# A change to a kernel

A Trainium2 kernel in raw Bass. Each change is traced through the code before it is run; then its result is given, and at the end why.

## The inputs

From the reference program:

~~~python
D_MODEL = 2048
BATCH = 1
SEQ = 512
DEPTH = 1
W_CONV = D_MODEL // 2
CONV_GROUPS = 8
W_MLSTM = D_MODEL - W_CONV
N_HEADS_M = 4
HEAD_DIM_M = W_MLSTM // N_HEADS_M
CONV_WIDTH = 3
CHUNK = 64
D_FF = 5632
LN_EPS = 1e-5
HEAD_NORM_EPS = 1e-6
N_IN = 3 * W_CONV + 4 * W_MLSTM + 2 * N_HEADS_M
kernel_name = "hybrid_shortconv_mlstm_convffn_deepnorm"
_drawn_inputs = setup_inputs
def setup_inputs(seed: int = 0) -> dict:
    key = jax.random.key(seed)
    ks = jax.random.split(key, 16)
    beta = (8 * DEPTH) ** -0.25
    nrm = jax.random.normal
    x = nrm(ks[0], (BATCH, SEQ, D_MODEL), jnp.float32)
    col_scale = jnp.ones((N_IN,), jnp.float32)
    col_scale = col_scale.at[2 * W_CONV:3 * W_CONV].set(beta)
    col_scale = col_scale.at[3 * W_CONV + 2 * W_MLSTM:3 * W_CONV + 3 * W_MLSTM].set(beta)
    w_in = nrm(ks[1], (DEPTH, D_MODEL, N_IN), jnp.float32) * (D_MODEL ** -0.5) * col_scale
    b_i = 0.1 * nrm(ks[2], (DEPTH, N_HEADS_M), jnp.float32)
    b_f = jnp.linspace(3.0, 6.0, N_HEADS_M, dtype=jnp.float32) + 0.1 * nrm(ks[3], (DEPTH, N_HEADS_M), jnp.float32)
    b_gates = jnp.concatenate([b_i, b_f], axis=-1)
    w_sc_conv = nrm(ks[4], (DEPTH, CONV_WIDTH, W_CONV), jnp.float32) * (CONV_WIDTH ** -0.5)
    mh_gain = 1.0 + 0.02 * nrm(ks[5], (DEPTH, W_MLSTM), jnp.float32)
    w_out = nrm(ks[6], (DEPTH, D_MODEL, D_MODEL), jnp.float32) * (D_MODEL ** -0.5) * beta
    ln1_g = 1.0 + 0.02 * nrm(ks[7], (DEPTH, D_MODEL), jnp.float32)
    ln1_b = 0.02 * nrm(ks[8], (DEPTH, D_MODEL), jnp.float32)
    w_up = nrm(ks[9], (DEPTH, D_MODEL, 2 * D_FF), jnp.float32) * (D_MODEL ** -0.5)
    w_ffn_conv = nrm(ks[10], (DEPTH, CONV_WIDTH, 2 * D_FF), jnp.float32) * (CONV_WIDTH ** -0.5)
    b_ffn_conv = 0.02 * nrm(ks[11], (DEPTH, 2 * D_FF), jnp.float32)
    w_down = nrm(ks[12], (DEPTH, D_FF, D_MODEL), jnp.float32) * (D_FF ** -0.5) * beta
    ln2_g = 1.0 + 0.02 * nrm(ks[13], (DEPTH, D_MODEL), jnp.float32)
    ln2_b = 0.02 * nrm(ks[14], (DEPTH, D_MODEL), jnp.float32)
    return {"x": x, "w_in": w_in, "b_gates": b_gates, "w_sc_conv": w_sc_conv,
            "mh_gain": mh_gain, "w_out": w_out, "ln1_g": ln1_g, "ln1_b": ln1_b,
            "w_up": w_up, "w_ffn_conv": w_ffn_conv, "b_ffn_conv": b_ffn_conv,
            "w_down": w_down, "ln2_g": ln2_g, "ln2_b": ln2_b}
def setup_inputs(seed=0):
    import zlib
    import numpy as np
    out = dict(_drawn_inputs(seed))
    spreads = {}
    factors = {'mh_gain': 21.367,
     'ln1_g': 2.709,
     'ln1_b': 2.721,
     'b_ffn_conv': 6.774,
     'ln2_g': 7.7,
     'ln2_b': 7.74}
    for name, (base, spread) in spreads.items():
        noise = np.random.default_rng([zlib.crc32(name.encode()), seed]).standard_normal(out[name].shape)
        drawn = base * np.exp(spread * noise) if base else spread * noise
        out[name] = __import__('jax').numpy.asarray(drawn.astype(out[name].dtype))
    for name, factor in factors.items():
        out[name] = (out[name] * factor).astype(out[name].dtype)
    return out
~~~

## The kernel

This version passes the check below. Parts that the changes do not touch are left out, as marked.

~~~python
from contextlib import ExitStack
import concourse.bass as bass
from concourse import mybir
F32 = mybir.dt.float32
F32R = mybir.dt.float32r
ALU = mybir.AluOpType
ACT = mybir.ActivationFunctionType
P = 128
SEQ, D, W_CONV, W_ML, D_FF = 512, 2048, 1024, 1024, 5632
HEADS = 4
HD = W_ML // HEADS
TW = 2048
KD = D // P
NS = SEQ // P
ALPHA = 2.0 ** 0.25
LN_EPS, HEAD_EPS = 1e-5, 1e-6
Q_SCALE = float(HD) ** -0.5
RAW, SPLIT = 3, 2
FCH = 4
GROUPS = D_FF // P // FCH
BODY = 3 * FCH
MIX = [("gates",)]
for _pair in range(HEADS // 2):
    MIX += [("v", _pair, q) for q in range(4)] + [("o", _pair, q) for q in range(4)]
    MIX += [("qk", 2 * _pair + s, j) for s in range(2) for j in range(4)]
MIX += [("conv", c, j) for c in range(W_CONV // P) for j in range(3)]
N_MIX = len(MIX)
N_OUT = 2 * KD
OUT0 = N_MIX
FF0 = N_MIX + N_OUT
CONV0 = MIX.index(("conv", 0, 0))
CONV_PEELED = 2
CONV_LOOP0 = CONV0 + 3 * CONV_PEELED
CONV_TURNS = (W_CONV // P - CONV_PEELED) // 2
assert CONV_LOOP0 % RAW == 0 and FF0 % RAW == 2 and BODY % 6 == 0
LAST_QK = {MIX.index(("qk", h, 3)): h for h in range(HEADS)}
B_O, B_S, B_V = 0, 2, 4
SC_AT = [0, 512, 896, 1152]
SC_W = [SEQ - P * j for j in range(NS)]
SC_ALL = sum(SC_W)
Y_CONV = 4096
G_X0, G_X1, G_T1, G_T2 = Y_CONV, Y_CONV + 768, Y_CONV + 1536, Y_CONV + 2048
HN_AT = Y_CONV + 1792
SC_BUF = Y_CONV + 4096 - SC_ALL
def build(nc, x_t, x_rows, w_mix, w_out, w_up, w_down, b_gates, conv_w, gain, ln1_cols, ffn_conv,
          ln1_rows, ln2_rows, ident_in, head_rows_in, causal_in, out):
    ctx = ExitStack()
    with ctx:
        def sb(name, shape, dt=F32, scope=ctx):
            return scope.enter_context(nc.sbuf_tensor(name, shape, dt))
        def sem(name):
            return ctx.enter_context(nc.semaphore(name))
        raw = sb("raw", [P, RAW, TW])
        w_hi = sb("w_hi", [P, SPLIT, TW], F32R)
        w_lo = sb("w_lo", [P, SPLIT, TW], F32R)
# ... lines 56 to 58 left out
        ident = sb("ident", [P, P])
        causal = sb("causal", [P, P])
        head_rows = sb("head_rows", [HEADS, HEADS, P])
        bg = sb("bg", [HEADS, 2])
        cw = sb("cw", [P, 8, 3])
        gain_c = sb("gain_c", [P, 8])
        ln1_c = sb("ln1_c", [P, 2, KD])
        fc = sb("fc", [P, 2 * D_FF // P * 4])
        gate_cols = sb("gate_cols", [P, 2, NS, HEADS])
        den = sb("den", [P, 4, NS])
        bstat = sb("bstat", [P, NS, 4, 6])
        mv = sb("mv", [P, NS, 2])
        std = sb("std", [P, NS])
        rstd = sb("rstd", [P, NS])
        eps = sb("eps", [P, 2])
        uc = sb("uc", [P, 2 + SEQ])
        ut = sb("ut", [P, SEQ])
        ux = sb("ux", [P, SEQ])
# ... lines 77 to 91 left out
            ln_rows = sb("ln_rows", [P, 2, D], F32, stage)
        ps = ctx.enter_context(nc.psum_tensor("ps", [P, 8, 512], F32))
        g_x0, g_x1 = (stream[0:HEADS, g:g + 768] for g in (G_X0, G_X1))
        g_t1, g_t2 = (stream[0:HEADS, g:g + 512] for g in (G_T1, G_T2))
# ... lines 96 to 99 left out
        x_raw = stream[:, :].rearrange("p (k t) -> p k t", k=KD)
        rows = stream[:, :].rearrange("p (c n) -> p c n", c=NS)
        consts_in = sem("consts_in")
        x_in = [sem(f"x_in{i}") for i in range(4)]
        raw_in = [sem(f"raw_in{i}") for i in range(RAW)]
        res_in = [sem(f"res_in{i}") for i in range(2)]
        ln1_in = sem("ln1_in")
        ln2_in = sem("ln2_in")
        x_hi, x_lo = sem("x_hi"), sem("x_lo")
        tile_hi, tile_lo, tile_done = sem("tile_hi"), sem("tile_lo"), sem("tile_done")
        pads = sem("pads")
        gate_dve, gate_act = sem("gate_dve"), sem("gate_act")
        gates_ready, gate_turned, gate_cols_ready = sem("gates_ready"), sem("gate_turned"), sem("gate_cols_ready")
        vp_hi, vp_lo, o_sig = sem("vp_hi"), sem("vp_lo"), sem("o_sig")
# ... lines 114 to 116 left out
        pv_done, norm_step, head_read = sem("pv_done"), sem("norm_step"), sem("head_read")
# ... lines 118 to 121 left out
        z_ready, ln_step, ln_var, ln_std, zn_ready = sem("z_ready"), sem("ln_step"), sem("ln_var"), sem("ln_std"), sem("zn_ready")
# ... lines 123 to 125 left out
        rstd_step = sem("rstd_step")
        pool_step, res_ready = sem("pool_step"), sem("res_ready")
        ff_step, ff_conv, silu_done, prod_ready = sem("ff_step"), sem("ff_conv"), sem("silu_done"), sem("prod_ready")
        h_h, h_l, down_done, down_free = sem("h_h"), sem("h_l"), sem("down_done"), sem("down_free")
        gained, out_ready, stored = sem("gained"), sem("out_ready"), sem("stored")
        def x1_piece(m):
            return x1_full[:, m % 8 // 2, m % 2 * 256:m % 2 * 256 + 256]
        def wait_x1_lo(eng, m):
            if m < KD or m % 2 == 0:
                eng.wait_ge(x1_lo_pool, m + 1 if m < KD else KD + (m - KD) // 2 + 1)
            else:
                eng.wait_ge(x1_lo_dve, (m - KD) // 2 + 1)
# ... lines 138 to 150 left out
        def _(sp):
            def load(src, n, s):
                if not (isinstance(n, int) and n < RAW):
                    sp.wait_ge(tile_lo, n - RAW + 1)
                sp.dma_start(raw[:, s % RAW, :], src).then_inc(raw_in[s % RAW], 16)
            def load_x(i):
                sp.dma_start(x_raw[:, 4 * i:4 * i + 4, :], x_t[4 * i:4 * i + 4].rearrange("k p t -> p k t")
                             ).then_inc(x_in[i], 16)
            load_x(0)
            load(w_mix[0], 0, 0)
            load_x(1)
            for dst, src in ((ident[:, :], ident_in), (causal[:, :], causal_in), (bg[:, :], b_gates),
                             (head_rows[:, :, :], head_rows_in), (cw[:, :, :], conv_w), (gain_c[:, :], gain),
                             (ln1_c[:, :, :], ln1_cols), (fc[:, :], ffn_conv)):
                sp.dma_start(dst, src).then_inc(consts_in, 16)
            load_x(2)
            load_x(3)
            for n in range(1, CONV_LOOP0):
                load(w_mix[n], n, n)
            with sp.Fori(0, CONV_TURNS) as i:
                for j in range(6):
# ... lines 172 to 178 left out
            def group(i, last):
                for j in range(7 if last else 8):
                    src = w_up[8 * i + 1 + j] if last else w_up[bass.ds(i * 8 + (1 + j), 1)].rearrange("o p n -> (o p) n")
                    load(src, i * BODY + (FF0 + 1 + j), j)
                for j in range(4):
                    at = (7 if last else 8) + j
                    src = w_down[4 * i + j] if last else w_down[bass.ds(i * 4 + j, 1)].rearrange("o p n -> (o p) n")
                    load(src, i * BODY + (FF0 + 1 + at), at)
# ... lines 187 to 190 left out
            for r in range(2):
                sp.dma_start(ln_rows[:, r, :], ln2_rows[r].partition_broadcast(P)).then_inc(ln2_in, 16)
            for c in range(NS):
                sp.wait_ge(out_ready, c + 1)
                sp.dma_start(out[c * P:(c + 1) * P, :], rows[:, c, :]).then_inc(stored, 16)
            sp.wait_ge(stored, 16 * NS)
        @block.gpsimd
        def _(pool):
            pool.memset(v_hi[:, :, :, HD:HD + 2].bitcast(F32), 1.0).then_inc(pads, 1)
            pool.memset(uc[:, 0:2], 0.0).then_inc(pads, 1)
            pool.memset(v_lo[:, :, :, HD:HD + 2].bitcast(F32), 0.0).then_inc(pads, 1)
            pool.memset(eps[:, 0:1], HEAD_EPS).then_inc(pads, 1)
            pool.memset(eps[:, 1:2], LN_EPS).then_inc(pads, 1)
            pool.wait_ge(y_turned, 8)
            pool.dma_start(rows[:, 0:2, :], x_rows[0:2].rearrange("c p n -> p c n")).then_inc(res_in[0], 16)
            pool.wait_ge(yc_l, 8)
            pool.dma_start(rows[:, 2:4, :], x_rows[2:4].rearrange("c p n -> p c n")).then_inc(res_in[1], 16)
            pool.wait_ge(tile_done, FF0)
            for r in range(2):
                pool.dma_start(ln_rows[:, r, :], ln1_rows[r].partition_broadcast(P)).then_inc(ln1_in, 16)
            for m in [*range(KD), *range(KD, 2 * KD, 2)]:
                pool.wait_ge(x1_h, m + 1)
                pool.tensor_tensor(act_lo[:, m // KD, m % KD, :], x1_piece(m), act_hi[:, m // KD, m % KD, :].bitcast(F32),
                                   ALU.subtract).then_inc(x1_lo_pool, 1)
            pool.wait_ge(ln1_in, 32)
            pool.tensor_scalar(ln_rows[:, :, :], ln_rows[:, :, :], ALPHA, None, ALU.mult).then_inc(pool_step, 1)
            pool.wait_ge(x1_turned, KD)
            pool.wait_ge(pool_step, 1)
            for c in range(NS):
                pool.tensor_tensor(rows[:, c, :], rows[:, c, :], ln_rows[:, 0, :], ALU.mult).then_inc(pool_step, 1)
                pool.wait_ge(pool_step, c + 2)
                pool.tensor_tensor(rows[:, c, :], rows[:, c, :], ln_rows[:, 1, :], ALU.add).then_inc(res_ready, 1)
            for c in range(NS):
                pool.wait_ge(gained, c + 1)
                pool.tensor_tensor(rows[:, c, :], rows[:, c, :], ln_rows[:, 1, :], ALU.add).then_inc(out_ready, 1)
        @block.scalar
        def _(act):
            def split(n, s, third):
                act.wait_ge(raw_in[s % RAW], third * 16 + 16)
                if not (isinstance(n, int) and n < SPLIT):
                    act.wait_ge(tile_done, n - SPLIT + 1)
                act.activation(w_hi[:, s % SPLIT, :], raw[:, s % RAW, :], ACT.Copy).then_inc(tile_hi, 1)
            def split_x(k):
                if k % 4 == 0:
                    act.wait_ge(x_in[k // 4], 16)
                act.activation(act_hi[:, :, k, :], x_raw[:, k, :].rearrange("p (a t) -> p a t", a=2),
                               ACT.Copy).then_inc(x_hi, 1)
            def mix_work(n):
                kind = MIX[n]
                h = LAST_QK.get(n)
                if n == 0:
                    act.wait_ge(gate_dve, 5)
                    act.activation(g_x1[:, 256:768], g_x1[:, 256:768], ACT.Exp, scale=-1.0).then_inc(gate_act, 1)
                    act.wait_ge(gate_act, 1)
                    act.activation(g_x1[:, 256:768], g_x1[:, 256:768], ACT.Ln, bias=1.0).then_inc(gate_act, 1)
                if n == 5:
                    act.wait_ge(gate_dve, 28)
                    act.activation(g_t2, g_t2, ACT.Exp, scale=-1.0).then_inc(gate_act, 1)
                if kind[0] == "v" and kind[2] == 3:
                    act.wait_ge(tile_done, n + 1)
                    if kind[1]:
# ... lines 252 to 261 left out
                    act.wait_ge(tile_done, n + 1)
                    act.wait_ge(scores_done, NS * kind[1]) if kind[1] else None
                    act.activation(qk_hi[:, kind[2], :], ps[:, B_V + kind[2], :], ACT.Copy).then_inc(qk_h, 1)
                if h is not None:
                    act.wait_ge(decay_arg, h + 1)
                    act.activation(sc, sc, ACT.Exp, scale=-1.0).then_inc(decay_exp, 1)
                if n - 1 in LAST_QK:
# ... lines 269 to 282 left out
            def turn_y(m):
                act.wait_ge(y_turned, m + 1)
                act.activation(ym_hi[:, m, :], ps[:, m % 4, :], ACT.Copy, scale=gain_c[:, m:m + 1]).then_inc(ym_h, 1)
            act.wait_ge(x_in[0], 16)
            for k in range(4):
                split_x(k)
            split(0, 0, 0)
            for k in range(4, KD):
                split_x(k)
            split(1, 1, 0)
            act.wait_ge(consts_in, 16 * 8)
            act.wait_ge(pads, 5)
            for n in range(CONV_LOOP0):
                split(n + 2, n + 2, (n + 2) // 3)
                if n >= CONV0:
                    if n - 1 in LAST_QK or n - 2 in LAST_QK:
                        mix_work(n)
# ... lines 300 to 312 left out
            def ln_sqrt(done, first, last):
                act.wait_ge(ln_var, done)
                act.activation(std[:, first:last], mv[:, first:last, 1], ACT.Sqrt, bias=eps[:, 1:2]).then_inc(ln_std, 1)
# ... lines 316 to 352 left out
            def group(i, last):
                for j in range(BODY - last):
                    if not (last and j >= BODY - 3):
                        s = j + 2
                        split(i * BODY + (FF0 + 1 + s), s, i * 4 + (FF0 + 1 + s) // 3)
                    if j < 7 and j % 2 == 0:
                        hidden(i, j // 2)
            split(FF0 + 2, FF0 + 2, (FF0 + 2) // 3)
            with act.Fori(0, GROUPS - 1) as i:
                group(i, False)
            group(GROUPS - 1, True)
            for c in range(NS):
                ln_sqrt(3 + c, c, c + 1)
        @block.vector
        def _(dve):
            def split(n, s):
                dve.wait_ge(tile_hi, n + 1)
                dve.tensor_tensor(w_lo[:, s % SPLIT, :], raw[:, s % RAW, :], w_hi[:, s % SPLIT, :].bitcast(F32),
                                  ALU.subtract).then_inc(tile_lo, 1)
            def split_x(k):
                dve.wait_ge(x_hi, k + 1)
                dve.tensor_tensor(act_lo[:, :, k, :], x_raw[:, k, :].rearrange("p (a t) -> p a t", a=2),
                                  act_hi[:, :, k, :].bitcast(F32), ALU.subtract).then_inc(x_lo, 1)
            def doubling(first, last, op, count):
                for s in range(first, last):
                    src, dst = (g_x0, g_x1) if s % 2 == 0 else (g_x1, g_x0)
                    dve.wait_ge(gate_dve, count + s - first)
                    dve.tensor_tensor(dst[:, 256:768], src[:, 256:768], src[:, 256 - 2 ** s:768 - 2 ** s],
                                      op).then_inc(gate_dve, 1)
            def gates_a():
                dve.wait_ge(consts_in, 16 * 8)
                dve.wait_ge(tile_done, 1)
                dve.tensor_scalar(g_t1, ps[0:HEADS, 0, :], bg[:, 0:1], None, ALU.add).then_inc(gate_dve, 1)
                dve.tensor_copy(g_t2, ps[32:32 + HEADS, 0, :]).then_inc(gate_dve, 1)
                dve.memset(g_x0[:, 0:256], 0.0)
                dve.memset(g_x1[:, 0:256], 0.0).then_inc(gate_dve, 1)
                dve.wait_ge(gate_dve, 2)
                dve.tensor_scalar(g_t2, g_t2, bg[:, 1:2], None, ALU.add).then_inc(gate_dve, 1)
                dve.wait_ge(gate_dve, 4)
                dve.scalar_tensor_tensor(g_x1[:, 256:768], g_t2, -1.0, g_t2, ALU.mult, ALU.max).then_inc(gate_dve, 1)
# ... lines 393 to 435 left out
            def mix_work(n):
                kind = MIX[n]
                if n - 1 in LAST_QK:
                    h = LAST_QK[n - 1]
                    dve.wait_ge(decay_ready, h + 1)
                    for j in range(NS):
                        dve.wait_ge(scores_done, NS * h + j + 1)
                        s = sc[:, SC_AT[j]:SC_AT[j] + SC_W[j]]
                        dve.scalar_tensor_tensor(s, ps[:, B_S + j % 2, 0:SC_W[j]], Q_SCALE, s, ALU.mult,
                                                 ALU.mult).then_inc(p_raw, 1)
                if n == 0:
                    gates_a()
                if kind[0] == "v" and kind[2] == 3:
                    for c in range(NS):
                        dve.wait_ge(vp_hi, NS * kind[1] + c + 1)
                        dve.tensor_tensor(v_lo[:, c, :, 0:HD], ps[:, B_V + c, :].rearrange("p (h e) -> p h e", h=2),
                                          v_hi[:, c, :, 0:HD].bitcast(F32), ALU.subtract).then_inc(vp_lo, 1)
                if n == 7:
                    dve.wait_ge(gate_turned, 1)
                    dve.tensor_copy(gate_cols[:, :, :, :], ps[:, B_V, 0:32].rearrange("p (a c h) -> p a c h", a=2, c=NS)
                                    ).then_inc(gate_cols_ready, 1)
                    dve.wait_ge(gate_cols_ready, 1)
                if kind[0] == "qk":
                    dve.wait_ge(qk_h, 4 * kind[1] + kind[2] + 1)
                    dve.tensor_tensor(qk_lo[:, kind[2], :], ps[:, B_V + kind[2], :],
                                      qk_hi[:, kind[2], :].bitcast(F32), ALU.subtract).then_inc(qk_l, 1)
                h = LAST_QK.get(n)
                if h is not None:
                    dve.wait_ge(g_spread, h + 1)
                    if h:
                        dve.wait_ge(p_h, h)
                    for j in range(NS):
                        last = dve.tensor_scalar(sc[:, SC_AT[j]:SC_AT[j] + SC_W[j]], ps[:, B_S, P * j:SEQ],
                                                 gate_cols[:, 0, j, h:h + 1], 0.0, ALU.subtract, ALU.max)
                    last.then_inc(decay_arg, 1)
            def mix_work_b(n):
                h = LAST_QK.get(n)
                if n == 0:
                    gates_b()
                if n == 1:
                    doubling(0, 5, ALU.add, 6)
                if n == 2:
                    doubling(5, 9, ALU.add, 11)
                    gates_mid()
                if n == 3:
                    doubling(0, 9, ALU.max, 18)
                if n == 5:
                    dve.wait_ge(gate_dve, 27)
                    dve.tensor_tensor(g_t2, g_t2, g_x1[:, 256:768], ALU.add).then_inc(gate_dve, 1)
                    dve.wait_ge(gate_act, 3)
# ... lines 486 to 516 left out
            def turn_y(m):
                dve.wait_ge(ym_h, m + 1)
                dve.scalar_tensor_tensor(ym_lo[:, m, :], ps[:, m % 4, :], gain_c[:, m:m + 1],
                                         ym_hi[:, m, :].bitcast(F32), ALU.mult, ALU.subtract).then_inc(ym_l, 1)
            dve.wait_ge(x_in[0], 16)
            for k in range(4):
                split_x(k)
            split(0, 0)
            for k in range(4, KD):
                split_x(k)
            split(1, 1)
            for n in range(CONV_LOOP0):
                if n < CONV0 or n - 1 in LAST_QK:
                    mix_work(n)
                split(n + 2, n + 2)
                mix_work_b(n)
# ... lines 533 to 630 left out
                dve.wait_ge(h_h, i * 4 + (pair + 1))
                dve.tensor_tensor(h_lo[:, pair, :], f_prod[:, :], h_hi[:, pair, :].bitcast(F32),
                                  ALU.subtract).then_inc(h_l, 1)
            def group(i, last):
                for j in range(BODY - last):
                    up = j + 1 if j < 7 else 0
                    is_up = j < (7 if last else 8)
                    if is_up:
                        dve.wait_ge(tile_done, i * BODY + (FF0 + 2 + j))
                        up_work(i if j < 7 else i + 1, up, last)
                    if is_up and not (last and j >= BODY - 3):
                        split(i * BODY + (FF0 + 3 + j), j + 2)
                    if j < 7 and j % 2 == 0:
                        hidden(i, j // 2)
                    if not is_up:
                        q = j - (7 if last else 8)
                        if q == 0:
                            dve.wait_ge(res_ready, NS)
                        for c in range(NS):
                            if c < NS - 1:
                                dve.wait_ge(down_done, i * 12 + (3 * q + c + 1))
                            else:
                                dve.wait_ge(tile_done, i * BODY + (FF0 + 2 + j))
                            x = rows[:, c, 512 * q:512 * q + 512]
                            dve.tensor_tensor(x, x, ps[:, B_V + c, :], ALU.add).then_inc(down_free, 1)
                            if last:
                                dve.wait_ge(down_free, i * 16 + NS + 4 * q + c + 1)
                                dve.bn_stats(bstat[:, c, q, :], x).then_inc(ln_step, 1)
                        if not (last and j >= BODY - 3):
                            split(i * BODY + (FF0 + 3 + j), j + 2)
            dve.sem_inc(down_free, NS)
            dve.wait_ge(tile_done, FF0 + 1)
            up_work(0, 0, True)
            split(FF0 + 2, FF0 + 2)
            with dve.Fori(0, GROUPS - 1) as i:
                group(i, False)
            group(GROUPS - 1, True)
            dve.wait_ge(ln2_in, 32)
            for c in range(NS):
                dve.wait_ge(ln_step, 16 + 13 + c)
                dve.bn_aggr(mv[:, c, :], bstat[:, c, :, :].rearrange("p a b -> p (a b)")).then_inc(ln_var, 1)
            for c in range(NS):
                dve.wait_ge(ln_std, 3 + c)
                dve.reciprocal(rstd[:, c:c + 1], std[:, c:c + 1]).then_inc(rstd_step, 1)
                dve.wait_ge(rstd_step, 3 + c)
                dve.tensor_scalar(rows[:, c, :], rows[:, c, :], mv[:, c, 0:1], rstd[:, c:c + 1], ALU.subtract,
                                  ALU.mult).then_inc(zn_ready, 1)
                dve.wait_ge(zn_ready, NS + c + 1)
                dve.tensor_tensor(rows[:, c, :], rows[:, c, :], ln_rows[:, 0, :], ALU.mult).then_inc(gained, 1)
        @block.tensor
        def _(pe):
            def mm3(dst, a, b, first, last):
                pe.matmul(dst, a[0], b[0], start=first, stop=False)
                pe.matmul(dst, a[0], b[1], start=False, stop=False)
                return pe.matmul(dst, a[1], b[0], start=False, stop=last)
            def w_tile(s, lo, hi):
                return w_hi[:, s % SPLIT, lo:hi], w_lo[:, s % SPLIT, lo:hi]
            def acts(k):
                return act_hi[:, :, k, :], act_lo[:, :, k, :]
# ... lines 690 to 692 left out
            def bank(b):
                return ps[:, b, :].rearrange("p (a t) -> p a t", a=2)
            def by_features(n, s, b):
                pe.wait_ge(tile_lo, n + 1)
                for k in range(KD):
                    if isinstance(n, int) and n == 0:
                        pe.wait_ge(x_lo, k + 1)
                    last = mm3(bank(b), w_tile(s, P * k, P * k + P), acts(k), k == 0, k == KD - 1)
                last.then_inc(tile_done, 1)
            def by_positions(n, b, q, left=None):
                pe.wait_ge(tile_lo, n + 1)
                for kk in range(4):
                    k = 4 * q + kk
                    for c in range(NS):
                        if left and k == 0:
                            pe.wait_ge(left[0], left[1] + c)
                        last = mm3(ps[:, b + c, :], acts_block(k, c), w_tile(n, 512 * kk, 512 * kk + 512),
                                   k == 0, k == KD - 1)
                last.then_inc(tile_done, 1)
# ... lines 712 to 743 left out
            def turn_gates():
                pe.wait_ge(consts_in, 16 * 8)
                pe.wait_ge(gates_ready, 1)
                pe.wait_ge(vp_lo, NS)
                for a, src in enumerate((g_t1, g_t2)):
                    for c in range(NS):
                        at = (a * NS + c) * HEADS
                        last = pe.transpose(ps[:, B_V, at:at + HEADS], src[:, P * c:P * c + P], ident[0:HEADS, 0:HEADS])
                last.then_inc(gate_turned, 1)
            def turn_y(m):
                pe.wait_ge(y_ready, 4 * (m // 2 + 1))
                if m < 4:
                    pe.wait_ge(head_read, NS * HEADS)
                    pe.wait_ge(p_l, HEADS)
                else:
                    pe.wait_ge(ym_l, m - 3)
                for c in range(NS):
                    last = pe.transpose(ps[:, m % 4, P * c:P * c + P], y_ml[:, c, P * m:P * m + P], ident[:, :])
                last.then_inc(y_turned, 1)
# ... lines 763 to 768 left out
            for n in range(CONV_LOOP0):
                kind = MIX[n]
                if kind[0] == "gates":
                    by_features(n, n, 0)
                elif kind[0] == "v":
                    by_positions(n, B_V, kind[2], (qk_l, 8 * kind[1] - 3) if kind[1] else None)
                elif kind[0] == "o":
                    if kind[2] == 0:
                        if kind[1] == 0:
                            pe.wait_ge(gate_dve, 2)
                        else:
                            pe.wait_ge(head_read, 2 * NS * kind[1])
                    by_positions(n, B_O, kind[2])
                elif kind[0] == "qk":
                    _, h, j = kind
                    if h % 2 == 0:
                        pe.wait_ge(vp_lo, NS * (h // 2 + 1))
                        pe.wait_ge(gate_cols_ready, 1)
                    else:
                        pe.wait_ge(qk_l, 4 * (h - 1) + j + 1)
                    by_features(n, n, B_V + j)
                else:
                    conv_tile(n, n, kind[1], kind[2])
                if n == 6:
                    turn_gates()
                if n in LAST_QK:
                    spread_g(LAST_QK[n])
# ... lines 796 to 854 left out
            def group(i, last_group):
                for j in range(BODY - last_group):
                    n = i * BODY + (FF0 + 1 + j)
                    if j < (7 if last_group else 8):
                        t = (j + 1) % 8
                        if not (isinstance(i, int) and i == 0 and j == 0):
                            pe.wait_ge(ff_conv, i * 8 + j)
                        by_features(n, FF0 + 1 + j, t % 2)
                        continue
                    q = j - (7 if last_group else 8)
                    pe.wait_ge(tile_lo, n + 1)
                    if q == 0:
                        pe.wait_ge(h_l, i * 4 + (3 if last_group else 4))
                    order = [(c, f) for c in range(NS) for f in range(FCH)]
                    if last_group and q == 0:
                        order = [(c, f) for c in range(NS) for f in range(FCH - 1)] + [(c, FCH - 1) for c in range(NS)]
                    for c, f in order:
                        if f == 0:
                            pe.wait_ge(down_free, i * 16 + (4 * q + c + 1))
                        if f == FCH - 1 and q == 0 and last_group:
                            pe.wait_ge(h_l, i * 4 + 4)
                        last = mm3(ps[:, B_V + c, :], (h_hi[:, f, P * c:P * c + P], h_lo[:, f, P * c:P * c + P]),
                                   w_tile(FF0 + 1 + j, 512 * f, 512 * f + 512), f == 0, f == FCH - 1)
                        if f == FCH - 1:
                            last.then_inc(down_done if c < NS - 1 else tile_done, 1)
# ... lines 880 to 882 left out
_SHAPES = [("x_t", (KD, P, SEQ)), ("x_rows", (NS, P, D)), ("w_mix", (N_MIX, P, TW)), ("w_out", (D, D)),
# ... lines 884 to 887 left out
def kernel(**inputs):
# ... lines 889 to 898 left out
    at = {"b": 0, "c": W_CONV, "h": 2 * W_CONV, "q": 3 * W_CONV, "k": 3 * W_CONV + W_ML,
          "v": 3 * W_CONV + 2 * W_ML, "o": 3 * W_CONV + 3 * W_ML, "g": 3 * W_CONV + 4 * W_ML}
    mix = np.zeros((N_MIX, P, TW), f32)
    for n, kind in enumerate(MIX):
# ... lines 903 to 907 left out
        elif kind[0] in ("v", "o"):
# ... lines 909 to 918 left out
    ffn_conv = pars.reshape(4, 2, nf, P).transpose(3, 2, 1, 0).reshape(P, 2 * nf * 4)
    head_rows = np.zeros((HEADS, HEADS, P), f32)
    for h in range(HEADS):
        head_rows[h, h] = 1.0
# ... lines 923 to 939 left out
    for name, shape in _SHAPES:
        given[name] = np.ascontiguousarray(arrays[name])
        assert given[name].shape == shape, name
        args.append(nc.dram_tensor(name, shape, F32, kind="ExternalInput").ap())
    out = nc.dram_tensor("out", (SEQ, D), F32, kind="ExternalOutput").ap()
# ... lines 945 to 948 left out
~~~

## The check

Each version is built for the chip and then run in the instruction-level simulator with its race detector on. The run must end, and the outputs must be finite and agree with the reference within bounds. A version can fail by a data race, a semaphore race, a deadlock, NaN or inf, wrong values, a read of memory that it has not written, or a refusal by the build. The simulator fills memory that was never written with NaN and refuses most reads of bytes that still belong to an earlier tile.

## Change 1, to the kernel above

~~~diff
--- before.py
+++ after.py
@@ -18,10 +18,13 @@
 RAW, SPLIT = 3, 2
 FCH = 4
 GROUPS = D_FF // P // FCH
+TAIL = 1280
 BODY = 3 * FCH
-MIX = [("gates",)]
+MIX = []
 for _pair in range(HEADS // 2):
     MIX += [("v", _pair, q) for q in range(4)] + [("o", _pair, q) for q in range(4)]
+    if _pair == 0:
+        MIX += [("gates",)]
     MIX += [("qk", 2 * _pair + s, j) for s in range(2) for j in range(4)]
 MIX += [("conv", c, j) for c in range(W_CONV // P) for j in range(3)]
 N_MIX = len(MIX)
@@ -29,12 +32,14 @@
 OUT0 = N_MIX
 FF0 = N_MIX + N_OUT
 CONV0 = MIX.index(("conv", 0, 0))
+GATES = MIX.index(("gates",))
 CONV_PEELED = 2
 CONV_LOOP0 = CONV0 + 3 * CONV_PEELED
 CONV_TURNS = (W_CONV // P - CONV_PEELED) // 2
 assert CONV_LOOP0 % RAW == 0 and FF0 % RAW == 2 and BODY % 6 == 0
 LAST_QK = {MIX.index(("qk", h, 3)): h for h in range(HEADS)}
-B_O, B_S, B_V = 0, 2, 4
+B_O, B_S, B_V, B_GATES, B_TURN = 0, 2, 4, 7, 1
+X_PARTS = [(0, 1), (1, 2), (2, 4), (4, 8), (8, 12), (12, 16)]
 SC_AT = [0, 512, 896, 1152]
 SC_W = [SEQ - P * j for j in range(NS)]
 SC_ALL = sum(SC_W)
@@ -70,6 +75,7 @@
         mv = sb("mv", [P, NS, 2])
         std = sb("std", [P, NS])
         rstd = sb("rstd", [P, NS])
+        nbias = sb("nbias", [P, NS])
         eps = sb("eps", [P, 2])
         uc = sb("uc", [P, 2 + SEQ])
         ut = sb("ut", [P, SEQ])
@@ -100,7 +106,9 @@
         x_raw = stream[:, :].rearrange("p (k t) -> p k t", k=KD)
         rows = stream[:, :].rearrange("p (c n) -> p c n", c=NS)
         consts_in = sem("consts_in")
-        x_in = [sem(f"x_in{i}") for i in range(4)]
+        x_in = [sem(f"x_in{i}") for i in range(len(X_PARTS))]
+        first_in = [sem(f"first_in{i}") for i in range(4)]
+        first_hi, first_lo = sem("first_hi"), sem("first_lo")
         raw_in = [sem(f"raw_in{i}") for i in range(RAW)]
         res_in = [sem(f"res_in{i}") for i in range(2)]
         ln1_in = sem("ln1_in")
@@ -127,7 +135,8 @@
         pool_step, res_ready = sem("pool_step"), sem("res_ready")
         ff_step, ff_conv, silu_done, prod_ready = sem("ff_step"), sem("ff_conv"), sem("silu_done"), sem("prod_ready")
         h_h, h_l, down_done, down_free = sem("h_h"), sem("h_l"), sem("down_done"), sem("down_free")
-        gained, out_ready, stored = sem("gained"), sem("out_ready"), sem("stored")
+        tail_bias, tail_normed, tail_step = sem("tail_bias"), sem("tail_normed"), sem("tail_step")
+        gained, out_dve, out_pool, stored = sem("gained"), sem("out_dve"), sem("out_pool"), sem("stored")
         def x1_piece(m):
             return x1_full[:, m % 8 // 2, m % 2 * 256:m % 2 * 256 + 256]
         def wait_x1_lo(eng, m):
@@ -154,18 +163,23 @@
                     sp.wait_ge(tile_lo, n - RAW + 1)
                 sp.dma_start(raw[:, s % RAW, :], src).then_inc(raw_in[s % RAW], 16)
             def load_x(i):
-                sp.dma_start(x_raw[:, 4 * i:4 * i + 4, :], x_t[4 * i:4 * i + 4].rearrange("k p t -> p k t")
-                             ).then_inc(x_in[i], 16)
+                a, b = X_PARTS[i]
+                sp.dma_start(x_raw[:, a:b, :], x_t[a:b].rearrange("k p t -> p k t")).then_inc(x_in[i], 16)
+            def load_first(q):
+                sp.dma_start(raw[:, 0, 512 * q:512 * q + 512], w_mix[0][:, 512 * q:512 * q + 512]).then_inc(first_in[q], 16)
+            load_first(0)
             load_x(0)
-            load(w_mix[0], 0, 0)
             load_x(1)
-            for dst, src in ((ident[:, :], ident_in), (causal[:, :], causal_in), (bg[:, :], b_gates),
-                             (head_rows[:, :, :], head_rows_in), (cw[:, :, :], conv_w), (gain_c[:, :], gain),
-                             (ln1_c[:, :, :], ln1_cols), (fc[:, :], ffn_conv)):
-                sp.dma_start(dst, src).then_inc(consts_in, 16)
+            load_first(1)
             load_x(2)
+            load_first(2)
+            load_first(3)
             load_x(3)
-            for n in range(1, CONV_LOOP0):
+            load(w_mix[1], 1, 1)
+            load_x(4)
+            load(w_mix[2], 2, 2)
+            load_x(5)
+            for n in range(3, CONV_LOOP0):
                 load(w_mix[n], n, n)
             with sp.Fori(0, CONV_TURNS) as i:
                 for j in range(6):
@@ -191,9 +205,11 @@
             for r in range(2):
                 sp.dma_start(ln_rows[:, r, :], ln2_rows[r].partition_broadcast(P)).then_inc(ln2_in, 16)
             for c in range(NS):
-                sp.wait_ge(out_ready, c + 1)
-                sp.dma_start(out[c * P:(c + 1) * P, :], rows[:, c, :]).then_inc(stored, 16)
-            sp.wait_ge(stored, 16 * NS)
+                sp.wait_ge(out_dve, c + 1)
+                sp.dma_start(out[c * P:(c + 1) * P, 0:TAIL], rows[:, c, 0:TAIL]).then_inc(stored, 16)
+                sp.wait_ge(out_pool, c + 1)
+                sp.dma_start(out[c * P:(c + 1) * P, TAIL:D], rows[:, c, TAIL:D]).then_inc(stored, 16)
+            sp.wait_ge(stored, 32 * NS)
         @block.gpsimd
         def _(pool):
             pool.memset(v_hi[:, :, :, HD:HD + 2].bitcast(F32), 1.0).then_inc(pads, 1)
@@ -201,6 +217,10 @@
             pool.memset(v_lo[:, :, :, HD:HD + 2].bitcast(F32), 0.0).then_inc(pads, 1)
             pool.memset(eps[:, 0:1], HEAD_EPS).then_inc(pads, 1)
             pool.memset(eps[:, 1:2], LN_EPS).then_inc(pads, 1)
+            for dst, src in ((ident[:, :], ident_in), (causal[:, :], causal_in), (bg[:, :], b_gates),
+                             (head_rows[:, :, :], head_rows_in), (cw[:, :, :], conv_w), (gain_c[:, :], gain),
+                             (ln1_c[:, :, :], ln1_cols), (fc[:, :], ffn_conv)):
+                pool.dma_start(dst, src).then_inc(consts_in, 16)
             pool.wait_ge(y_turned, 8)
             pool.dma_start(rows[:, 0:2, :], x_rows[0:2].rearrange("c p n -> p c n")).then_inc(res_in[0], 16)
             pool.wait_ge(yc_l, 8)
@@ -221,31 +241,36 @@
                 pool.wait_ge(pool_step, c + 2)
                 pool.tensor_tensor(rows[:, c, :], rows[:, c, :], ln_rows[:, 1, :], ALU.add).then_inc(res_ready, 1)
             for c in range(NS):
-                pool.wait_ge(gained, c + 1)
-                pool.tensor_tensor(rows[:, c, :], rows[:, c, :], ln_rows[:, 1, :], ALU.add).then_inc(out_ready, 1)
+                part = rows[:, c, TAIL:D]
+                pool.wait_ge(tail_normed, c + 1)
+                pool.tensor_tensor(part, part, ln_rows[:, 0, TAIL:D], ALU.mult).then_inc(tail_step, 1)
+                pool.wait_ge(tail_step, c + 1)
+                pool.tensor_tensor(part, part, ln_rows[:, 1, TAIL:D], ALU.add).then_inc(out_pool, 1)
         @block.scalar
         def _(act):
             def split(n, s, third):
-                act.wait_ge(raw_in[s % RAW], third * 16 + 16)
+                act.wait_ge(raw_in[s % RAW], third * 16 + (16 if s % RAW else 0))
                 if not (isinstance(n, int) and n < SPLIT):
                     act.wait_ge(tile_done, n - SPLIT + 1)
                 act.activation(w_hi[:, s % SPLIT, :], raw[:, s % RAW, :], ACT.Copy).then_inc(tile_hi, 1)
+            def split_first(q):
+                act.wait_ge(first_in[q], 16)
+                act.activation(w_hi[:, 0, 512 * q:512 * q + 512], raw[:, 0, 512 * q:512 * q + 512],
+                               ACT.Copy).then_inc(first_hi, 1)
             def split_x(k):
-                if k % 4 == 0:
-                    act.wait_ge(x_in[k // 4], 16)
+                for i, (a, b) in enumerate(X_PARTS):
+                    if k == a:
+                        act.wait_ge(x_in[i], 16)
                 act.activation(act_hi[:, :, k, :], x_raw[:, k, :].rearrange("p (a t) -> p a t", a=2),
                                ACT.Copy).then_inc(x_hi, 1)
             def mix_work(n):
                 kind = MIX[n]
                 h = LAST_QK.get(n)
-                if n == 0:
+                if n == GATES:
                     act.wait_ge(gate_dve, 5)
                     act.activation(g_x1[:, 256:768], g_x1[:, 256:768], ACT.Exp, scale=-1.0).then_inc(gate_act, 1)
                     act.wait_ge(gate_act, 1)
                     act.activation(g_x1[:, 256:768], g_x1[:, 256:768], ACT.Ln, bias=1.0).then_inc(gate_act, 1)
-                if n == 5:
-                    act.wait_ge(gate_dve, 28)
-                    act.activation(g_t2, g_t2, ACT.Exp, scale=-1.0).then_inc(gate_act, 1)
                 if kind[0] == "v" and kind[2] == 3:
                     act.wait_ge(tile_done, n + 1)
                     if kind[1]:
@@ -262,6 +287,9 @@
                     act.wait_ge(tile_done, n + 1)
                     act.wait_ge(scores_done, NS * kind[1]) if kind[1] else None
                     act.activation(qk_hi[:, kind[2], :], ps[:, B_V + kind[2], :], ACT.Copy).then_inc(qk_h, 1)
+                if n == GATES + 3:
+                    act.wait_ge(gate_dve, 28)
+                    act.activation(g_t2, g_t2, ACT.Exp, scale=-1.0).then_inc(gate_act, 1)
                 if h is not None:
                     act.wait_ge(decay_arg, h + 1)
                     act.activation(sc, sc, ACT.Exp, scale=-1.0).then_inc(decay_exp, 1)
@@ -283,16 +311,26 @@
             def turn_y(m):
                 act.wait_ge(y_turned, m + 1)
                 act.activation(ym_hi[:, m, :], ps[:, m % 4, :], ACT.Copy, scale=gain_c[:, m:m + 1]).then_inc(ym_h, 1)
-            act.wait_ge(x_in[0], 16)
-            for k in range(4):
-                split_x(k)
-            split(0, 0, 0)
-            for k in range(4, KD):
+            act.wait_ge(pads, 5)
+            act.activation(std[:, 0:1], eps[:, 0:1], ACT.Copy)
+            split_first(0)
+            split_x(0)
+            split_x(1)
+            split_first(1)
+            split_x(2)
+            split_x(3)
+            split_first(2)
+            split_first(3)
+            act.wait_ge(first_hi, 4)
+            act.sem_inc(tile_hi, 1)
+            for k in range(4, 8):
                 split_x(k)
             split(1, 1, 0)
             act.wait_ge(consts_in, 16 * 8)
-            act.wait_ge(pads, 5)
             for n in range(CONV_LOOP0):
+                if n < 2:
+                    for k in range(8 + 4 * n, 12 + 4 * n):
+                        split_x(k)
                 split(n + 2, n + 2, (n + 2) // 3)
                 if n >= CONV0:
                     if n - 1 in LAST_QK or n - 2 in LAST_QK:
@@ -361,14 +399,23 @@
             with act.Fori(0, GROUPS - 1) as i:
                 group(i, False)
             group(GROUPS - 1, True)
-            for c in range(NS):
-                ln_sqrt(3 + c, c, c + 1)
+            for c in range(NS + 1):
+                if c < NS:
+                    ln_sqrt(3 + c, c, c + 1)
+                if c:
+                    act.wait_ge(tail_bias, c)
+                    act.activation(rows[:, c - 1, TAIL:D], rows[:, c - 1, TAIL:D], ACT.Identity,
+                                   bias=nbias[:, c - 1:c], scale=rstd[:, c - 1:c]).then_inc(tail_normed, 1)
         @block.vector
         def _(dve):
             def split(n, s):
                 dve.wait_ge(tile_hi, n + 1)
                 dve.tensor_tensor(w_lo[:, s % SPLIT, :], raw[:, s % RAW, :], w_hi[:, s % SPLIT, :].bitcast(F32),
                                   ALU.subtract).then_inc(tile_lo, 1)
+            def split_first(q):
+                dve.wait_ge(first_hi, q + 1)
+                at = slice(512 * q, 512 * q + 512)
+                dve.tensor_tensor(w_lo[:, 0, at], raw[:, 0, at], w_hi[:, 0, at].bitcast(F32), ALU.subtract).then_inc(first_lo, 1)
             def split_x(k):
                 dve.wait_ge(x_hi, k + 1)
                 dve.tensor_tensor(act_lo[:, :, k, :], x_raw[:, k, :].rearrange("p (a t) -> p a t", a=2),
@@ -381,9 +428,9 @@
                                       op).then_inc(gate_dve, 1)
             def gates_a():
                 dve.wait_ge(consts_in, 16 * 8)
-                dve.wait_ge(tile_done, 1)
-                dve.tensor_scalar(g_t1, ps[0:HEADS, 0, :], bg[:, 0:1], None, ALU.add).then_inc(gate_dve, 1)
-                dve.tensor_copy(g_t2, ps[32:32 + HEADS, 0, :]).then_inc(gate_dve, 1)
+                dve.wait_ge(tile_done, GATES + 1)
+                dve.tensor_scalar(g_t1, ps[0:HEADS, B_GATES, :], bg[:, 0:1], None, ALU.add).then_inc(gate_dve, 1)
+                dve.tensor_copy(g_t2, ps[32:32 + HEADS, B_GATES, :]).then_inc(gate_dve, 1)
                 dve.memset(g_x0[:, 0:256], 0.0)
                 dve.memset(g_x1[:, 0:256], 0.0).then_inc(gate_dve, 1)
                 dve.wait_ge(gate_dve, 2)
@@ -443,16 +490,16 @@
                         s = sc[:, SC_AT[j]:SC_AT[j] + SC_W[j]]
                         dve.scalar_tensor_tensor(s, ps[:, B_S + j % 2, 0:SC_W[j]], Q_SCALE, s, ALU.mult,
                                                  ALU.mult).then_inc(p_raw, 1)
-                if n == 0:
+                if n == GATES:
                     gates_a()
                 if kind[0] == "v" and kind[2] == 3:
                     for c in range(NS):
                         dve.wait_ge(vp_hi, NS * kind[1] + c + 1)
                         dve.tensor_tensor(v_lo[:, c, :, 0:HD], ps[:, B_V + c, :].rearrange("p (h e) -> p h e", h=2),
                                           v_hi[:, c, :, 0:HD].bitcast(F32), ALU.subtract).then_inc(vp_lo, 1)
-                if n == 7:
+                if n == GATES + 4:
                     dve.wait_ge(gate_turned, 1)
-                    dve.tensor_copy(gate_cols[:, :, :, :], ps[:, B_V, 0:32].rearrange("p (a c h) -> p a c h", a=2, c=NS)
+                    dve.tensor_copy(gate_cols[:, :, :, :], ps[:, B_TURN, 0:32].rearrange("p (a c h) -> p a c h", a=2, c=NS)
                                     ).then_inc(gate_cols_ready, 1)
                     dve.wait_ge(gate_cols_ready, 1)
                 if kind[0] == "qk":
@@ -470,16 +517,14 @@
                     last.then_inc(decay_arg, 1)
             def mix_work_b(n):
                 h = LAST_QK.get(n)
-                if n == 0:
+                if n == GATES:
                     gates_b()
-                if n == 1:
-                    doubling(0, 5, ALU.add, 6)
-                if n == 2:
-                    doubling(5, 9, ALU.add, 11)
+                if n == GATES + 1:
+                    doubling(0, 9, ALU.add, 6)
                     gates_mid()
-                if n == 3:
+                if n == GATES + 2:
                     doubling(0, 9, ALU.max, 18)
-                if n == 5:
+                if n == GATES + 3:
                     dve.wait_ge(gate_dve, 27)
                     dve.tensor_tensor(g_t2, g_t2, g_x1[:, 256:768], ALU.add).then_inc(gate_dve, 1)
                     dve.wait_ge(gate_act, 3)
@@ -518,14 +563,23 @@
                 dve.wait_ge(ym_h, m + 1)
                 dve.scalar_tensor_tensor(ym_lo[:, m, :], ps[:, m % 4, :], gain_c[:, m:m + 1],
                                          ym_hi[:, m, :].bitcast(F32), ALU.mult, ALU.subtract).then_inc(ym_l, 1)
-            dve.wait_ge(x_in[0], 16)
-            for k in range(4):
-                split_x(k)
-            split(0, 0)
-            for k in range(4, KD):
+            split_first(0)
+            split_x(0)
+            split_x(1)
+            split_first(1)
+            split_x(2)
+            split_x(3)
+            split_first(2)
+            split_first(3)
+            dve.wait_ge(first_lo, 4)
+            dve.sem_inc(tile_lo, 1)
+            for k in range(4, 8):
                 split_x(k)
             split(1, 1)
             for n in range(CONV_LOOP0):
+                if n < 2:
+                    for k in range(8 + 4 * n, 12 + 4 * n):
+                        split_x(k)
                 if n < CONV0 or n - 1 in LAST_QK:
                     mix_work(n)
                 split(n + 2, n + 2)
@@ -631,6 +685,19 @@
                 dve.wait_ge(h_h, i * 4 + (pair + 1))
                 dve.tensor_tensor(h_lo[:, pair, :], f_prod[:, :], h_hi[:, pair, :].bitcast(F32),
                                   ALU.subtract).then_inc(h_l, 1)
+            def finish(c):
+                part = rows[:, c, 0:TAIL]
+                dve.wait_ge(ln_std, 3 + c)
+                dve.reciprocal(rstd[:, c:c + 1], std[:, c:c + 1]).then_inc(rstd_step, 1)
+                dve.wait_ge(rstd_step, 3 + c)
+                dve.scalar_tensor_tensor(nbias[:, c:c + 1], mv[:, c, 0:1], -1.0, rstd[:, c:c + 1], ALU.mult,
+                                         ALU.mult).then_inc(tail_bias, 1)
+                dve.wait_ge(ln2_in, 32)
+                dve.scalar_tensor_tensor(part, part, mv[:, c, 0:1], ln_rows[:, 0, 0:TAIL], ALU.subtract,
+                                         ALU.mult).then_inc(gained, 1)
+                dve.wait_ge(gained, c + 1)
+                dve.scalar_tensor_tensor(part, part, rstd[:, c:c + 1], ln_rows[:, 1, 0:TAIL], ALU.mult,
+                                         ALU.add).then_inc(out_dve, 1)
             def group(i, last):
                 for j in range(BODY - last):
                     up = j + 1 if j < 7 else 0
@@ -656,6 +723,11 @@
                             if last:
                                 dve.wait_ge(down_free, i * 16 + NS + 4 * q + c + 1)
                                 dve.bn_stats(bstat[:, c, q, :], x).then_inc(ln_step, 1)
+                            if last and q == 3:
+                                dve.wait_ge(ln_step, 16 + 13 + c)
+                                dve.bn_aggr(mv[:, c, :], bstat[:, c, :, :].rearrange("p a b -> p (a b)")).then_inc(ln_var, 1)
+                                if c:
+                                    finish(c - 1)
                         if not (last and j >= BODY - 3):
                             split(i * BODY + (FF0 + 3 + j), j + 2)
             dve.sem_inc(down_free, NS)
@@ -665,18 +737,7 @@
             with dve.Fori(0, GROUPS - 1) as i:
                 group(i, False)
             group(GROUPS - 1, True)
-            dve.wait_ge(ln2_in, 32)
-            for c in range(NS):
-                dve.wait_ge(ln_step, 16 + 13 + c)
-                dve.bn_aggr(mv[:, c, :], bstat[:, c, :, :].rearrange("p a b -> p (a b)")).then_inc(ln_var, 1)
-            for c in range(NS):
-                dve.wait_ge(ln_std, 3 + c)
-                dve.reciprocal(rstd[:, c:c + 1], std[:, c:c + 1]).then_inc(rstd_step, 1)
-                dve.wait_ge(rstd_step, 3 + c)
-                dve.tensor_scalar(rows[:, c, :], rows[:, c, :], mv[:, c, 0:1], rstd[:, c:c + 1], ALU.subtract,
-                                  ALU.mult).then_inc(zn_ready, 1)
-                dve.wait_ge(zn_ready, NS + c + 1)
-                dve.tensor_tensor(rows[:, c, :], rows[:, c, :], ln_rows[:, 0, :], ALU.mult).then_inc(gained, 1)
+            finish(NS - 1)
         @block.tensor
         def _(pe):
             def mm3(dst, a, b, first, last):
@@ -695,14 +756,17 @@
             def by_features(n, s, b):
                 pe.wait_ge(tile_lo, n + 1)
                 for k in range(KD):
-                    if isinstance(n, int) and n == 0:
-                        pe.wait_ge(x_lo, k + 1)
                     last = mm3(bank(b), w_tile(s, P * k, P * k + P), acts(k), k == 0, k == KD - 1)
                 last.then_inc(tile_done, 1)
             def by_positions(n, b, q, left=None):
-                pe.wait_ge(tile_lo, n + 1)
+                if n:
+                    pe.wait_ge(tile_lo, n + 1)
                 for kk in range(4):
                     k = 4 * q + kk
+                    if n == 0:
+                        pe.wait_ge(first_lo, kk + 1)
+                    if n < 4:
+                        pe.wait_ge(x_lo, k + 1)
                     for c in range(NS):
                         if left and k == 0:
                             pe.wait_ge(left[0], left[1] + c)
@@ -744,11 +808,11 @@
             def turn_gates():
                 pe.wait_ge(consts_in, 16 * 8)
                 pe.wait_ge(gates_ready, 1)
-                pe.wait_ge(vp_lo, NS)
+                pe.wait_ge(o_sig, NS)
                 for a, src in enumerate((g_t1, g_t2)):
                     for c in range(NS):
                         at = (a * NS + c) * HEADS
-                        last = pe.transpose(ps[:, B_V, at:at + HEADS], src[:, P * c:P * c + P], ident[0:HEADS, 0:HEADS])
+                        last = pe.transpose(ps[:, B_TURN, at:at + HEADS], src[:, P * c:P * c + P], ident[0:HEADS, 0:HEADS])
                 last.then_inc(gate_turned, 1)
             def turn_y(m):
                 pe.wait_ge(y_ready, 4 * (m // 2 + 1))
@@ -769,27 +833,26 @@
             for n in range(CONV_LOOP0):
                 kind = MIX[n]
                 if kind[0] == "gates":
-                    by_features(n, n, 0)
+                    pe.wait_ge(vp_lo, NS)
+                    by_features(n, n, B_GATES)
                 elif kind[0] == "v":
                     by_positions(n, B_V, kind[2], (qk_l, 8 * kind[1] - 3) if kind[1] else None)
                 elif kind[0] == "o":
-                    if kind[2] == 0:
-                        if kind[1] == 0:
-                            pe.wait_ge(gate_dve, 2)
-                        else:
-                            pe.wait_ge(head_read, 2 * NS * kind[1])
+                    if kind[2] == 0 and kind[1]:
+                        pe.wait_ge(head_read, 2 * NS * kind[1])
                     by_positions(n, B_O, kind[2])
                 elif kind[0] == "qk":
                     _, h, j = kind
                     if h % 2 == 0:
                         pe.wait_ge(vp_lo, NS * (h // 2 + 1))
-                        pe.wait_ge(gate_cols_ready, 1)
+                        if B_V + j == B_GATES:
+                            pe.wait_ge(gate_dve, 2)
                     else:
                         pe.wait_ge(qk_l, 4 * (h - 1) + j + 1)
                     by_features(n, n, B_V + j)
                 else:
                     conv_tile(n, n, kind[1], kind[2])
-                if n == 6:
+                if n == GATES + 4:
                     turn_gates()
                 if n in LAST_QK:
                     spread_g(LAST_QK[n])
~~~

### Trace

1. The hunks in order.
 - Constants: `TAIL = 1280`; the gates tile moves from index 0 to `GATES`; `B_GATES = 7`, `B_TURN = 1`; six `X_PARTS`.
 - Buffers and semaphores: `nbias`, `first_in`, `first_hi`, `first_lo`, `tail_bias`, `tail_normed`, `tail_step`, `out_dve`, `out_pool`.
 - SP: tile 0 arrives in quarters on `first_in`, constants leave SP, each output chunk is stored as two column parts.
 - Pool: issues the constant DMAs; the final loop handles columns 1280 to 2047 after `tail_normed`.
 - ACT: the `raw_in` target changes, `split_first` is added, x splits are spread out, gate triggers shift, a tail activation is added.
 - DVE: matching splits, gates in bank 7, the turned copy from bank 1, `finish(c)` partly inside the last group.
 - PE: `x_lo`/`first_lo` waits move into `by_positions`, gates go to bank 7, turned gates to bank 1.

2. Does the `raw_in[0]` count still fit? Tile 0 now increments `first_in` only, so tile 3 brings `raw_in[0]` to 16. `third * 16 + (16 if s % RAW else 0)` gives 16 for n=3 and 32 for n=6. Slot 1 at n=1 gives 16, at n=4 gives 32. In the FF group s=j+2 and `FF0 % RAW == 2`, so n and s agree modulo 3. The counts fit.

3. Tile 0 start-up. ACT writes quarter q of `w_hi` and increments `first_hi`; DVE waits `first_hi >= q+1`, writes `w_lo`, increments `first_lo`. PE for n=0 waits `first_lo >= kk+1` and `x_lo >= k+1`. Could `sem_inc(tile_lo, 1)` run early? DVE waits `first_lo >= 4` just before it, and `split(1, 1)` is the next increment, so tile_lo=2 still means tile 1. SP reloads slot 0 for n=3 at tile_lo>=1, after both readers. Likewise `tile_hi` follows `first_hi >= 4`.

4. Does the split x loading deadlock? ACT at n=0 splits k=8..11, then `split(2)` waits tile_done>=1. PE tile 0 needs k=0..3, which DVE has supplied. Tile 1 needs x_lo up to 8 and tile_lo 2, both done before DVE's loop. Tile 2 needs 12, given at DVE n=0; tile 3 needs 16, given at n=1 before `split(3)`. ACT's `split(3)` waits tile_done>=2, which needs only x_lo 8. All x is consumed before the gates overwrite `stream` at n=8.

5. Gate indices: v is 0..3, o is 4..7, GATES=8, qk of pair 0 is 9..16, so `LAST_QK` keys start 12, 16. PE at n=8 waits `vp_lo >= 4`: ACT and DVE have then read bank 7. DVE `gates_a` waits tile_done>=9, matching tile 8. Tile 12 (head 0, j=3) rewrites bank 7 after `gate_dve >= 2`, the two reads of that bank. The o tile at n=4 meets an unused bank 0, so its removed wait costs nothing.

6. Gate counts: 5 after `gates_a`, and the old waits put 6 after `gates_b`. `doubling(0, 9, ADD, 6)` waits 6+s; the old second half waited 11+s-5, the same numbers. Fifteen, then `gates_mid` to 18, the max pass to 27, the add to 28. At n=11 ACT emits qk_hi before waiting 28; DVE needs qk_h>=3 before its add. The order avoids a cycle.

7. Turned gates. PE at n=12 finishes tile 12, then waits `gates_ready` and `o_sig >= 4`. The increment of `o_sig` is in left-out lines (part of mix_work), as is that of `gates_ready`. DVE at n=12 waits `gate_turned`, copies bank 1 and waits `gate_cols_ready` before producing `decay_arg`. PE's printed path into n=12 needs nothing later from DVE, so no cycle shows. The exact reuse of bank 1 in values is left out.

8. LN2 inside the last group. For q=3, ln_step reaches 16+12+c+1=29+c, equal to `16 + 13 + c`. `finish(0)` at c=1 waits ln_std>=3; ACT's first `ln_sqrt` waits ln_var>=3, given at c=0. ACT's next sqrt waits ln_var>=4, which DVE gives before `finish(0)`; only then does ACT wait tail_bias. `finish(1)` needs ln_std 4, emitted before ACT's tail activation. ACT's last `split` needs the q=1 tile, not q=3. PE's q=3 needs adds of q=2 only. No deadlock.

9. The ACT tail writes `rows[:, c, TAIL:D]`. DVE's add and bn_stats of that chunk precede `bn_aggr` through the ln_step wait, hence tail_bias. `nbias = -mean*rstd` is written before `tail_bias` increments, and `rstd` was waited through `rstd_step`. Identity with scale `rstd` and bias `nbias` gives (x-mean)*rstd; the Trainium skill allows per-partition pointers for both. DVE's part is columns 0:1280 with its own `gained` wait. Stores: 8 DMAs times 16 = 128 = `32 * NS`. The warm-up write to `std` reads `eps` after pads=5.

10. Who writes the `ln_rows` bytes that Pool reads at the end, and what orders them? SP's `sp.dma_start(ln_rows[:, r, :], ln2_rows[r]...)` increments `ln2_in`. The old Pool loop waited `gained`, which DVE incremented after `dve.wait_ge(ln2_in, 32)`. The new loop runs `pool.wait_ge(tail_normed, c + 1)`, then reads `ln_rows[:, 0, TAIL:D]`. `tail_normed` comes from ACT after `tail_bias`.

11. In `finish(c)` the `nbias` instruction with `.then_inc(tail_bias, 1)` stands before `dve.wait_ge(ln2_in, 32)`. For c=0 the chain is ln_var 3, ln_std 3, rstd_step 3, tail_bias 1, tail_normed 1, Pool read: no link contains `ln2_in`. The old DVE wait before the aggregation is removed by the diff. Could another path carry it? The printed Pool block waits `ln1_in`, never `ln2_in`. The FF loads on SP use other semaphores, and the Trainium skill says DMAs on one queue are not ordered by it; only the completion semaphore shows that data landed.

12. For c=1, tail_bias 2 follows `finish(0)` and its `ln2_in` wait, so c=1..3 are ordered. With c=0 both the multiply by row 0 and the add of row 1 read bytes against two unordered DMA writes. If the DMA happened to land early the values would be right, but the accesses remain unordered.

13. Weighing: start-up, gates and tail counts close as far as printed. The one fault met is Pool's c=0 read of `ln_rows` with no wait on the LN2 load. A left-out wait on ACT or DVE for `ln2_in` could hide it, but nothing printed suggests one. The forecast is a data race on `ln_rows` at the first tail chunk.

Verdict before the run: it fails with a data race (chance of passing: 14 in 100).

### Result

The version failed with a data race.

~~~text
RaceCondition: Single-core race (core 0)
READ(ln_rows) without proper synchronization with prior op WRITE(ln_rows) that updates ln2_in to 16, but this READ only waited on ln2_in >= 0. The prior op is SDMA packets on HWDGE queue of SP (qSPDynamicHW) engines 0,1,2,3,4,5,6,7,8,9,10,11,12,13,14,15 (#230 on engine 0).
Prior Instruction I-417 :  SP DMACopy wait:S[res_ready]>=4 out=[dt.float32@ln_rows_set:[[4096, 128], [1, 2048]]] in=[dt.float32@ln2_rows_set:[[0, 128], [1, 2048]]] queue=qSPDynamicHW mode=Copy oob_is_err=True cce_op=AluOpType.bypass single_packet=False ant_dge_precooked=True  update:S[ln2_in]+=16
Current Instruction I-523 :  PL TensorTensor wait:S[tail_normed]>=1 out=[dt.float32@stream_set+1280:[[8192, 128], [1, 768]]] in=[dt.float32@stream_set+1280:[[8192, 128], [1, 768]], dt.float32@ln_rows_set+1280:[[4096, 128], [1, 768]]] op=AluOpType.mult  update:S[tail_step]++1
~~~

## Trying a fix

Steps 10 to 12 found this fault: the read is Pool's multiply I-523, which waits only `tail_normed` >= 1, and the write is SP's load I-417 of `ln_rows`, whose `ln2_in` increment that chain for c=0 never includes. The repair has to put both loads, `ln2_in` at 32, before Pool's first tail read.

~~~diff
--- before.py
+++ after.py
@@ -243,4 +243,5 @@
             for c in range(NS):
                 part = rows[:, c, TAIL:D]
+                pool.wait_ge(ln2_in, 32)
                 pool.wait_ge(tail_normed, c + 1)
                 pool.tensor_tensor(part, part, ln_rows[:, 0, TAIL:D], ALU.mult).then_inc(tail_step, 1)
~~~

Pool now waits for the full 32 of `ln2_in`, two loads of 16, before it reads either row, so both reads follow both writes. SP issues the loads after `res_ready` reaches 4, which Pool has already given by then, so the wait adds no cycle. DVE keeps its own wait for its columns. The remaining risk is a second fault that the race stopped the run from reaching, in the later tail chunks or the stores. Chance of passing: 88 in 100.

The patched version passed the check.

The pass confirms that the race on `ln_rows` is gone and that the check finds no other fault; the patched version was not run on a chip. The wait cures the fault. After c=0 its repeats are already met, so it can hold back only chunk 0's multiply, until both loads have landed. Moving `dve.wait_ge(ln2_in, 32)` above the `nbias` instruction in `finish` would also mend it, but would hold ACT's first tail activation too.

## Why change 1 failed

Before the change, Pool waited on `gained`, which DVE raised after `dve.wait_ge(ln2_in, 32)`, so one wait carried both orders.

The rule is on the DMA page of the Trainium skill: only the full completion increment shows that data has landed. A chip could therefore be harmed: a late DMA would leave Pool reading the `ALPHA`-scaled LN1 rows in chunk 0. How often that would happen is not run.

The trace in hindsight. The forecast before the run was right. Steps 10 and 11 decided it, by following `tail_normed` back to an increment that stands before the `ln2_in` wait; step 12 limits it correctly to c=0. Step 6's total of 18 after `gates_mid` and step 7's increments of `o_sig` and `gates_ready` rest on left-out lines. The result settles step 13's doubt: the checker found no left-out wait carrying `ln2_in` to this read. The patched version adds only the Pool wait, and its pass is consistent with steps 2 to 9 closing their doubts in the simulator.

To carry over. When a consumer is moved from one semaphore to an earlier link of a split-up chain, check for every trip, the first included, that the completion wait of each operand still lies before the increment it now waits on, or stands in the consumer's own program before the read.
